# A change to a kernel

A Trainium2 kernel in raw Bass. Each change is traced through the code before it is run; then its result is given, and at the end why.

## The inputs

From the reference program:

~~~python
D_MODEL = 1024
BATCH = 1
SEQ = 256
DEPTH = 2
DEC_BATCH = 8
DEC_SEQ = 8
PAST_LEN = 2048
PAGE_SIZE = 128
D_MIX = D_MODEL
D_A = D_MIX // 2
N_A = 64
H_A = D_A // N_A
D_B = D_MIX - D_A
H_B = 4
DK_B = D_B // H_B
R_W = 64
R_A = 64
R_G = 128
RWKV_COLS = 3 * D_A + R_W + R_A + R_G
MLSTM_COLS = 4 * D_B + 2 * H_B
IN_COLS = RWKV_COLS + MLSTM_COLS
RWKV_SPLITS = [D_A, 2 * D_A, 3 * D_A, 3 * D_A + R_W, 3 * D_A + R_W + R_A]
MLSTM_SPLITS = [2 * D_B, 3 * D_B, 4 * D_B, 4 * D_B + H_B]
CONV_W = 4
CHUNK = 64
D_FF = 2816
ALPHA = (2.0 * DEPTH) ** 0.25
BETA = (8.0 * DEPTH) ** -0.25
LN_EPS = 1e-5
GN_EPS = 64e-5
MH_EPS = 1e-6
kernel_name = 'hymba_rwkv7_mlstm_macaron_deepnorm_step'
~~~

The reference program's inputs, by name, type and shape:

~~~text
x_prompt: float32 [1, 256, 1024]
x_sample: float32 [8, 8, 1024]
state_shift: float32 [2, 8, 1792]
state_wkv: float32 [2, 8, 8, 64, 64]
state_conv: float32 [2, 8, 3, 1024]
state_C: float32 [2, 8, 4, 128, 128]
state_n: float32 [2, 8, 4, 128]
state_m: float32 [2, 8, 4]
ffn1_wg: float32 [2, 1024, 2816]
ffn1_wu: float32 [2, 1024, 2816]
ffn1_wd: float32 [2, 2816, 1024]
ln1_g: float32 [2, 1024]
ln1_b: float32 [2, 1024]
w_in: float32 [2, 1024, 3848]
mu_shift: float32 [2, 1792]
w0: float32 [2, 512]
w2: float32 [2, 64, 512]
a0: float32 [2, 512]
a2: float32 [2, 64, 512]
g2: float32 [2, 128, 512]
k_k: float32 [2, 512]
k_a: float32 [2, 512]
r_k: float32 [2, 8, 64]
gn_g: float32 [2, 512]
gn_b: float32 [2, 512]
conv_w: float32 [2, 4, 1024]
conv_b: float32 [2, 1024]
i_bias: float32 [2, 4]
f_bias: float32 [2, 4]
mh_g: float32 [2, 512]
w_out: float32 [2, 1024, 1024]
ln2_g: float32 [2, 1024]
ln2_b: float32 [2, 1024]
ffn2_wg: float32 [2, 1024, 2816]
ffn2_wu: float32 [2, 1024, 2816]
ffn2_wd: float32 [2, 2816, 1024]
ln3_g: float32 [2, 1024]
ln3_b: float32 [2, 1024]
~~~

## The kernel

This version passes the check below. Parts that the changes do not touch are left out, as marked.

~~~python
import math
from contextlib import ExitStack
import concourse.bass as bass
from concourse import mybir
ALU = mybir.AluOpType
ACT = mybir.ActivationFunctionType
F32 = mybir.dt.float32
F32R = mybir.dt.float32r
AX_X = mybir.AxisListType.X
P = 128
NEG = -1e30
E_HALF = math.exp(-0.5)
class Signal:
    def __init__(self, sem, n, head=0):
        self.sem, self.n, self.head = sem, n, head
    def by(self, L, k):
        return L * self.n + (self.head + k)
def hymba_kernel(nc, I, O):
# ... lines 19 to 22 left out
    T = TP + TS
    HA, NA = I["state_wkv"].shape[2:4]
    HB, DK = I["state_C"].shape[2:4]
# ... lines 26 to 34 left out
    CH = 64
    NPC = TP // CH
    NCH = NPC + 1
    NJ = DA // P
    NRW = 3 * NJ + 2
    NQK = 2 * DB // P
    NIN = NQK + 2 * HB + NRW
# ... lines 42 to 47 left out
    NTT = 3
    TT = [(0, P), (P, P), (2 * P, TS)]
    assert T == 320 and TP == 2 * P and NA == CH == TS and 2 * NA == P == DK and RW == CH and KT == 8 and ST == 8
    RS = 4
    NUP, NDN = 2 * NFF, NFF // 2
    FFN = NUP + 2 * NDN
    U1 = 0
    WI = U1 + FFN
    WO = WI + NIN
    U2 = WO + KT
    NPOS = U2 + FFN
# ... lines 59 to 66 left out
    with ExitStack() as ctx:
        def sb(name, shape, dt=F32):
            return ctx.enter_context(nc.sbuf_tensor(name, shape, dt))
        def signal(name, n, head=0):
            return Signal(ctx.enter_context(nc.semaphore(name)), n, head)
# ... lines 72 to 103 left out
        V_W0, V_A0, V_KK, V_KA, V_RK, V_GG, V_GB, V_MH = (NRW + NJ * i for i in range(8))
# ... lines 105 to 109 left out
        vec = sb("vec", [P, NV1 + NV2])
# ... lines 111 to 116 left out
        scratch = sb("scratch", [P, SCW])
# ... lines 118 to 147 left out
        og = area(0, HB, T)
# ... lines 149 to 180 left out
        uv = area(16584, NCH, NJ, 2, CH)
# ... lines 182 to 222 left out
        PART = [slice(q * CH, (q + 1) * CH) for q in range(2)]
        bank = [ctx.enter_context(nc.psum_tensor(f"bank{i}", [P, 512], F32)) for i in range(8)]
# ... lines 225 to 227 left out
        used = signal("used", NPOS)
# ... lines 229 to 260 left out
        out_ready = signal("out_ready", NIN - NRW)
# ... lines 262 to 291 left out
        kv_ready = signal("kv_ready", 2 * NTT)
        og_ready = signal("og_ready", 1)
        tile_mm = signal("tile_mm", NTT)
        wlog_ready = signal("wlog_ready", NTT)
        wexp_ready = signal("wexp_ready", NTT)
        tile_w = signal("tile_w", NTT)
        num_mm = signal("num_mm", NTT)
        num_ready = signal("num_ready", NTT)
# ... lines 300 to 307 left out
        hvar_ready = signal("hvar_ready", 2)
# ... lines 309 to 315 left out
        score_mm = signal("score_mm", 2 * NCH)
        score_ready = signal("score_ready", 2 * NCH)
        ati_ready = signal("ati_ready", NCH)
        bkh_ready = signal("bkh_ready", 1)
        NLV = [6] * NPC + [3]
        NSTEP = sum(NLV)
        t1_mm = signal("t1_mm", NSTEP - NCH)
        t1_ready = signal("t1_ready", NSTEP)
# ... lines 324 to 330 stand in the diff
        samples_mm = signal("samples_mm", 4)
        s0sum_ready = signal("s0sum_ready", 1)
        r_mm = signal("r_mm", NPC - 1)
# ... lines 334 to 347 left out
        gmean_ready = signal("gmean_ready", NCH)
        gdev_ready = signal("gdev_ready", NCH)
        gvar_ready = signal("gvar_ready", NCH)
# ... lines 351 to 389 left out
        def heads4(b, at=0):
            return b[:, at * NJ * CH:(at + 1) * NJ * CH].rearrange("p (j v) -> p j v", j=NJ)
# ... lines 392 to 457 left out
        def values_of_tile(pe, L, n):
            if n:
                pe.wait_ge(kv_ready.sem, kv_ready.by(L, n))
# ... lines 461 to 468 left out
        def tile_scores(pe, L, n):
            at, rows, _ = tile_views(n)
            if n == 0:
                pe.wait_ge(kv_ready.sem, kv_ready.by(L, 5))
# ... lines 473 to 488 left out
            b, at = (6, h) if h < 3 else (5, 1)
            return bank[b][:, at * (DK + 1):(at + 1) * (DK + 1)]
# ... lines 491 to 497 stand in the diff
                if n == 1:
                    pe.matmul(num_of(h, rows), qh[:, h, 0:rows], Caug[:, h, :], start=False, stop=True)
# ... lines 500 to 504 left out
        def samples_of_heads(pe, L, h):
            if h == 0:
                pe.wait_ge(c0_in.sem, c0_in.by(L, 64))
                pe.wait_ge(tile_w.sem, tile_w.by(L, NTT))
# ... lines 509 to 528 left out
        def left_over(pe, L, u):
            kind, i = LEFT[u]
            b = bank[4 + u % 3]
            if u == 0:
                pe.wait_ge(num_ready.sem, num_ready.by(L, NTT))
# ... lines 534 to 541 left out
            elif kind == "H":
# ... lines 543 to 546 left out
            elif kind == "N":
# ... lines 548 to 553 left out
            last.then_inc(left_mm.sem, 1)
        VALUES, KEYS, RVS, ENDS, MEMS = 1, 1 + NCH, 1 + 2 * NCH, 4 + 2 * NCH, 5 + 2 * NCH
        NSIDE = MEMS + SB // 2
# ... lines 557 to 568 stand in the diff
                c = k - VALUES
                for j in range(NJ):
                    for q, part in enumerate(PART):
# ... lines 572 to 574 left out
            elif k < RVS:
                if k == KEYS:
                    pe.wait_ge(bkh_ready.sem, bkh_ready.by(L, 1))
                for j in range(NJ):
                    last = pe.transpose(b[:, j * P:(j + 1) * P],
                                        bkh[:, j, k - KEYS, :, :].rearrange("p s t -> p (s t)"), ident[:, :])
            elif k < ENDS:
                for n, c in enumerate(RV[k - RVS]):
                    for j in range(NJ):
                        for q in range(2):
                            at = (n * NJ + j) * NA
                            last = pe.matmul(b[PART[1 - q], at:at + NA], scores[PART[1 - q], c, j, q, 0, :],
                                             uv[PART[1 - q], c, j, q, :], start=True, stop=True)
            elif k < MEMS:
# ... lines 589 to 591 left out
            else:
                if k == MEMS:
                    pe.wait_ge(wkv_in.sem, wkv_in.by(L, 64))
                for i in range(2):
                    for jj in range(NJ // 2):
                        at = (i * NJ // 2 + jj) * P
                        last = pe.transpose(b[:, at:at + P], wkv_rows[:, 2 * (k - MEMS) + i, jj, :], ident[:, :])
# ... lines 599 to 614 left out
        def product(pe, L, n):
            lv, c = LEVELS[n]
            pe.wait_ge(x_copied.sem, x_copied.by(L, max(LEVELS.index((lv - 1, c)) + 1, NCH - 1)))
# ... lines 618 to 636 left out
        def scores_of_chunk(pe, L, c):
            if c == 0:
                pe.wait_ge(ab_ready.sem, ab_ready.by(L, 1))
            if c < 2:
                pe.wait_ge(out_ready.sem, out_ready.by(L, NIN - NRW - 2 + 2 * c))
# ... lines 642 to 653 left out
        def own_part_of_y(pe, out, c):
            for j in range(NJ):
                for q, part in enumerate(PART):
                    last = pe.matmul(out[part, j * NA:(j + 1) * NA], scores[:, c, j, q, 1, :], uv[:, c, j, q, :],
                                     start=(j == 0), stop=False, skip_group_check=True)
# ... lines 659 to 665 stand in the diff
                    last = pe.matmul(sums[part, j, :, b * ST:(b + 1) * ST], s0[part, b, j, :],
                                     ar[part, j, NPC, :, b * ST:(b + 1) * ST], start=True, stop=True)
            if j == NJ - 1:
# ... lines 669 to 692 left out
        def samples_memory_after(pe, L, i):
# ... lines 694 to 697 left out
            for q, part in enumerate(PART):
                pe.matmul(bank[4 + j][part, :], uv[:, NPC, j, q, :], bktm[j][q], start=True, stop=False,
# ... lines 700 to 703 left out
                                     decay[part, b, j, :], start=False, stop=(b == SB - 1), skip_group_check=True)
            last.then_inc(ss_mm.sem, 1)
        def recurrence(pe, L):
# ... lines 707 to 713 stand in the diff
                    for j in range(NJ):
                        for q, part in enumerate(PART):
                            last = pe.matmul(bank[0][PART[1 - q], j * NA:(j + 1) * NA], ar[part, j, c, 0, :],
# ... lines 717 to 740 left out
                for j in range(NJ):
                    for q, part in enumerate(PART):
                        last = pe.matmul(bank[0][part, (NJ + j) * NA:(NJ + j + 1) * NA], bkt[c][:, j, q, :],
                                         uv[:, c, j, q, :], start=True, stop=True)
# ... lines 745 to 776 left out
        def tensor_mixers(pe, L):
# ... lines 778 to 789 left out
            pe.wait_ge(score_ready.sem, score_ready.by(L, 2 * NCH))
# ... lines 791 to 814 left out
        def rwkv_tile_previous(act, L, t):
            n = RT[t]
            act.wait_ge(used.sem, used.by(L, WI + t + 1))
# ... lines 818 to 822 left out
            act.activation(seqs(rm[:, n, TP:T])[:, :, 1:ST], seqs(b[:, TP:T])[:, :, 0:ST - 1], ACT.Identity,
                           scale=mu).then_inc(prev_ready.sem, 1)
        def mlstm_tile_out(act, L, t):
            kind, n = MT[t - NRW]
            act.wait_ge(used.sem, used.by(L, WI + t + 1))
            b = bank[t % RS]
            if kind == "v":
                last = act.activation(mv[:, n, :], b[:, 0:T], ACT.Copy)
            elif kind == "o":
                last = act.activation(og[:, n, :], b[:, 0:T], ACT.Copy)
            else:
                act.activation(pq[n][:, LEAD:S0C], b[:, 0:TP], ACT.Copy)
                act.activation(hist(pq[n])[:, :, LEAD:SEG], seqs(b[:, TP:T]), ACT.Copy)
                last = act.activation(ends[:, :, :, n], b[:, TP - ST:T].rearrange("p (s t) -> p s t", t=ST)[
                    :, :, ST - LEAD:ST], ACT.Copy)
            last.then_inc(out_ready.sem, 1)
# ... lines 839 to 862 left out
        def first_exponents(act, L):
# ... lines 864 to 867 left out
            act.activation(e1[:, :, :], cum[:, :, :], ACT.Exp, scale=-E_HALF).then_inc(exp_ready.sem, 1)
        def logarithms(act, L):
# ... lines 870 to 874 left out
            act.activation(kksq[:, :, :], kksq[:, :, :], ACT.Exp, scale=-0.5).then_inc(kk_norm.sem, 1)
        def second_exponents(act, L):
            act.wait_ge(cumx_ready.sem, cumx_ready.by(L, 1))
            act.activation(e2[:, :, :], e2[:, :, :], ACT.Exp, scale=-E_HALF).then_inc(exp_ready.sem, 1)
            act.activation(lw[:, :, :], cum[:, :, :], ACT.Exp, scale=E_HALF).then_inc(exp_ready.sem, 1)
        def copy_gate_columns(act, L):
            act.wait_ge(cols_turned.sem, cols_turned.by(L, 1))
            act.activation(n0[:, :, :], bank[4][:, 64:64 + SB * HB].rearrange("p (b h) -> p b h", b=SB), ACT.Copy)
            for n in range(NTT):
                rows = TT[n][1]
                src = bank[4][0:rows, n * 3 * HB:(n + 1) * 3 * HB].rearrange("p (q h) -> p q h", q=3)
                act.activation(cols[0:rows, n, 0, :], src[:, 0, :], ACT.Copy)
# ... lines 887 to 889 left out
        def copy_keys(act, L, n):
            rows = TT[n][1]
            act.wait_ge(kv_turned.sem, kv_turned.by(L, n + 1))
            for h in range(HB):
                last = act.activation(kt[0:rows, n, h, :], bank[4 + n][0:rows, h * DK:(h + 1) * DK], ACT.Identity,
                                      scale=cols[0:rows, n, 2, h:h + 1])
            if n == 2:
                for h in range(0, HB, 2):
                    last = act.activation(kt[PART[1], 2, h, :], bank[6][PART[1], h * DK:(h + 1) * DK], ACT.Identity,
                                          scale=cols[PART[1], 2, 2, h:h + 1])
            last.then_inc(kv_ready.sem, 1)
        def copy_values(act, L, n):
            rows = TT[n][1]
            act.wait_ge(kv_turned.sem, kv_turned.by(L, NTT + n + 1))
            if n == 2:
                act.activation(va[PART[1], 2, 0:HB:2, 0:DK],
                               bank[5][PART[1], :].rearrange("p (h d) -> p h d", h=HB)[:, 0:HB:2, :], ACT.Copy)
# ... lines 907 to 918 stand in the diff
            if n:
                act.activation(rexp[:, 0:HB * rows], bank[5][:, 0:HB * rows], ACT.Exp)
            act.wait_ge(wlog_ready.sem, wlog_ready.by(L, n + 1))
            act.activation(wexp[0:rows, :, 0:rows], wexp[0:rows, :, 0:rows], ACT.Exp).then_inc(wexp_ready.sem, 1)
        def copy_nums(act, L, n):
            rows = TT[n][1]
            act.wait_ge(num_mm.sem, num_mm.by(L, n + 1))
            if n == 2:
                for q, part in enumerate(PART):
                    last = act.activation(num[0:TS, n, q:HB:2, :], bank[4][part, 0:2 * (DK + 1)].rearrange(
                        "p (h d) -> p h d", h=2), ACT.Copy)
                last.then_inc(num_ready.sem, 1)
                return
            act.activation(num[0:rows, n, 0:3, :], bank[4][0:rows, 0:3 * (DK + 1)].rearrange("p (h d) -> p h d", h=3),
                           ACT.Copy)
            act.activation(num[0:rows, n, 3, :], bank[5][0:rows, 0:DK + 1], ACT.Copy).then_inc(num_ready.sem, 1)
        def head_squares(act, L, g):
# ... lines 936 to 942 stand in the diff
            act.wait_ge(hvar_ready.sem, hvar_ready.by(L, g + 1))
            rows, at = ((P, 0), (TS, 48))[g]
            n = HB * (2 - g)
            act.activation(small[0:rows, at + 24:at + 24 + n], small[0:rows, at + 16:at + 16 + n], ACT.Sqrt).then_inc(
# ... lines 947 to 955 stand in the diff
                chunks_ = RV[k - RVS]
                last = act.activation(yr[:, slot(chunks_[0]):slot(chunks_[-1]) + 1, :, :].rearrange(
                    "p c j v -> p (c j v)"), b[:, 0:len(chunks_) * NJ * NA], ACT.Copy)
            elif k < MEMS:
                for i, (s0_, s1_) in enumerate(END_ROWS):
                    rows = slice(0, (s1_ - s0_) * END_BLOCK)
                    last = act.activation(ctail[rows, i, :], b[rows, i * P:(i + 1) * P], ACT.Copy)
            else:
                i = k - MEMS
                last = act.activation(s0[:, 2 * i:2 * i + 2, :, :].rearrange("p b j v -> p (b j v)"), b[:, :],
                                      ACT.Copy)
            last.then_inc(side_copied.sem, 1)
        def copy_growth(act, L, n):
            lv, c = LEVELS[n]
            act.wait_ge(x_mm.sem, x_mm.by(L, n + 1))
            for q in range(2):
                rows = slice(0, P) if lv < NLV[c] - 1 else PART[1 - q]
                last = act.activation(xx[rows, c, q, :, :].rearrange("p j s -> p (j s)"),
                                      bank[growth_bank(n) + q][rows, 0:NJ * CH], ACT.Copy)
            last.then_inc(x_copied.sem, 1)
        SPREAD = (0, 1, 2, NPC, 3)
        def deviations(act, L, i):
            y = yr[:, slot(SPREAD[i]), :, :]
            act.wait_ge(gmean_ready.sem, gmean_ready.by(L, i + 1))
            for j in range(NJ):
                at = slot(SPREAD[i]) * NJ + j
                act.activation(y[:, j, :], y[:, j, :], ACT.Identity, bias=gnst[:, 0, at:at + 1])
# ... lines 983 to 986 left out
        def copy_memory(act, L, i):
            j = MEMORIES[i]
            act.wait_ge(ss_mm.sem, ss_mm.by(L, i + 2))
            act.activation(wkv_out[:, :, j, :], bank[4 + j][:, :].rearrange("p (b k) -> p b k", b=SB),
                           ACT.Copy).then_inc(sw_ready.sem, 1)
        def scalar_recurrence(act, L, split_hi):
            for c in range(NPC):
                if c == 2:
                    act.wait_ge(samples_mm.sem, samples_mm.by(L, 1))
                    act.activation(s0sum[:, :, :, :].rearrange("p j s t -> p (j s t)"), bank[3][:, :],
                                   ACT.Copy).then_inc(s0sum_ready.sem, 1)
                if c == 3:
                    act.wait_ge(samples_mm.sem, samples_mm.by(L, 3))
                    act.activation(uv[PART[1], NPC, :, 1, :], heads4(bank[3])[PART[1]],
                                   ACT.Copy).then_inc(us_ready.sem, 1)
                act.wait_ge(u_mm.sem, u_mm.by(L, c + 1))
                act.activation(uv[PART[1], c, :, 1, :], heads4(bank[1])[PART[1]], ACT.Copy).then_inc(u_ready.sem, 1)
                if c == 3:
                    act.wait_ge(samples_mm.sem, samples_mm.by(L, 4))
                    act.activation(yr[:, slot(NPC), :, :], heads4(bank[3]), ACT.Copy).then_inc(ys_ready.sem, 1)
                if c:
# ... lines 1008 to 1014 stand in the diff
            act.wait_ge(ss_mm.sem, ss_mm.by(L, 1))
            act.activation(pwkv_out[:, :, :], heads4(bank[1]), ACT.Copy).then_inc(sw_ready.sem, 1)
            deviations(act, L, 4)
            for part in range(2):
                cols_ = slice(0, NPC * NJ) if part == 0 else slice(NPC * NJ, NCH * NJ)
# ... lines 1020 to 1026 left out
            for j in range(NJ):
                act.wait_ge(ya_ready.sem, ya_ready.by(L, j + 1))
                act.activation(xh[:, j, :], ya[:, j, :], ACT.Copy).then_inc(ya_hi.sem, 1)
# ... lines 1030 to 1063 stand in the diff
            return t.rearrange("p j t -> p (j t)")
        def chunks(t):
            return t.rearrange("p j (c t) -> p j c t", t=CH)
        def col(at, j):
            return vec[:, at + j:at + j + 1]
        def level_mask(lv):
            return bcast(lvmask[:, lv, :].rearrange("p (o t) -> p o t", o=1), 1, NJ)
        def presets(dve, L):
            dve.tensor_scalar(omu, vec[:, V_MU:V_MU + NRW], -1.0, 1.0, ALU.mult, ALU.add)
            dve.wait_ge(hist_turned.sem, hist_turned.by(L, 1))
            dve.memset(rm[:, :, 0:1], 0.0)
            mu = vec[:, V_MU:V_MU + NRW].rearrange("p (n o) -> p n o", o=1)
# ... lines 1076 to 1189 left out
        def conv(dve, L, n):
            dve.wait_ge(out_ready.sem, out_ready.by(L, OUT_OF_QK + n + 1))
# ... lines 1192 to 1272 left out
        def head_spreads(dve, L, g):
# ... lines 1274 to 1283 left out
            dve.tensor_scalar(stat(2), stat(2), MH_EPS, None, ALU.add).then_inc(hvar_ready.sem, 1)
# ... lines 1285 to 1292 left out
        def left_over_done(dve, L, u):
# ... lines 1294 to 1303 left out
            elif kind == "H":
                at, rows = TT[i]
                if i == 0:
                    dve.wait_ge(og_ready.sem, og_ready.by(L, 1))
# ... lines 1308 to 1342 left out
        def vector_recurrence(dve, L, split_lo):
            tt, stt = dve.tensor_tensor, dve.scalar_tensor_tensor
            for c in range(NPC):
                if c:
                    dve.wait_ge(r_mm.sem, r_mm.by(L, c))
                    tt(rsb[:, :, :], heads4(bank[0]), yr[:, slot(c), :, :], ALU.add).then_inc(r_ready.sem, 1)
                if c == 3:
                    dve.wait_ge(samples_mm.sem, samples_mm.by(L, 3))
                    dve.tensor_copy(uv[PART[0], NPC, :, 0, :], heads4(bank[3])[PART[0]]).then_inc(us_ready.sem, 1)
# ... lines 1352 to 1354 left out
                dve.tensor_copy(uv[PART[0], c, :, 0, :], heads4(bank[1])[PART[0]]).then_inc(u_ready.sem, 1)
# ... lines 1356 to 1376 left out
                if c == 2:
                    dve.wait_ge(samples_mm.sem, samples_mm.by(L, 2))
                    tt(rsb_s[:, :, :], heads4(bank[3]), yr[:, slot(NPC), :, :], ALU.add).then_inc(rs_ready.sem, 1)
# ... lines 1380 to 1384 left out
            for part, (first, n) in enumerate(((0, NPC), (NPC, 1))):
                dve.wait_ge(gsd_ready.sem, gsd_ready.by(L, part + 1))
                sd = gnst[:, 1, first * NJ:(first + n) * NJ]
                dve.reciprocal(sd, sd)
                dve.drain()
                ys = yr[:, first:first + n, :, :].rearrange("p c j v -> p (c j) v")
                tt(ys, ys, bcast(sd.rearrange("p (n o) -> p n o", o=1), 2, NA), ALU.mult).then_inc(yn_ready.sem, 1)
            dve.wait_ge(yb_hi.sem, yb_hi.by(L, 1))
            tt(xl[:, NJ:KT, :], og[:, :, :], xh[:, NJ:KT, :].bitcast(F32), ALU.subtract).then_inc(yb_split.sem, 1)
# ... lines 1394 to 1407 left out
            mix_lo(dve, L, NJ - 1)
        def copy_tokens(dve, L, c):
            dve.wait_ge(side_mm.sem, side_mm.by(L, VALUES + c + 1))
# ... lines 1411 to 1417 stand in the diff
                if c < NCH:
                    tri = scmask[:, 0 if c < NPC else 1, :, :].rearrange("p (o s) t -> p o (s t)", o=1)
                    for q in range(2):
# ... lines 1421 to 1426 left out
                    dve.wait_ge(qk_ready.sem, qk_ready.by(L, NQK))
                if c:
# ... lines 1429 to 1435 stand in the diff
                if n in LOGS_AT:
                    tile_logs(dve, L, 1 + LOGS_AT.index(n))
                dve.wait_ge(t1_mm.sem, t1_mm.by(L, n - NCH + 1))
                tt(t1[:, c, :, :], heads4(bank[n % 2]), level_mask(lv), ALU.mult).then_inc(t1_ready.sem, 1)
                if n == NCH:
                    copy_tokens(dve, L, NCH - 1)
                if n in PRODUCTS_AT:
                    tile_products(dve, L, PRODUCTS_AT.index(n))
                if n in ADDED_AT:
                    memory_added(dve, L, ADDED_AT.index(n))
# ... lines 1446 to 1450 left out
                if n in MEANS_AT:
                    head_means(dve, L, MEANS_AT.index(n))
                if n in SPREADS_AT:
                    head_spreads(dve, L, SPREADS_AT.index(n))
                if n in SCALED_AT:
                    head_scaled(dve, L, SCALED_AT.index(n))
# ... lines 1457 to 1461 left out
        PRODUCTS_AT = (6, 11, 16)
        ADDED_AT = (8, 13)
# ... lines 1464 to 1470 stand in the diff
            pool.drain()
            pool.affine_select(out=ident[:, :], in_=ident[:, :], compare_op=ALU.not_equal, fill=1.0, base=0,
# ... lines 1473 to 1604 left out
        def pool_mixers(pool, L):
# ... lines 1606 to 1639 left out
            pool.wait_ge(kv_ready.sem, kv_ready.by(L, 2 * NTT))
# ... lines 1641 to 1649 left out
            pool.wait_ge(tile_mm.sem, tile_mm.by(L, NTT))
            for j in range(NJ):
                pool.tensor_tensor(decay[:, :, j, :], bcast(id64[:, :].rearrange("p (o t) -> p o t", o=1), 1, SB),
# ... lines 1653 to 1664 stand in the diff
            pool.wait_ge(hvar_ready.sem, hvar_ready.by(L, 2))
            memory_term(pool, L, 2)
            pool.wait_ge(x_copied.sem, x_copied.by(L, NSTEP))
# ... lines 1668 to 1681 left out
        def each(eng, first, count, body):
            turns = count // RS
            if turns > 1:
                with eng.Fori(0, turns) as i:
                    for u in range(RS):
                        body(first + u, i)
            else:
                for u in range(RS * turns):
                    body(first + u, 0)
            for u in range(RS * turns, count):
                body(first + u, 0)
# ... lines 1693 to 1715 left out
        def _(sp):
            tok = [I["x_prompt"][0, 0:P, :], I["x_prompt"][0, P:2 * P, :],
                   I["x_sample"].rearrange("b t d -> (b t) d")]
            for n, (_, rows) in enumerate(TT):
                sp.dma_start(xrows[0:rows, n, :], tok[n]).then_inc(rows_in[n].sem, 16)
            for L in range(DEPTH):
                def load(p, i, src):
                    slot = slot_of(L, p)
                    dst = raw[:, slot, :].rearrange("p (k n) -> p k n", n=src.shape[-1])
                    if L or p >= RS:
                        sp.wait_ge(lo_ready.sem, lo_ready.by(L, RS * i + p - RS + 1))
                    sp.dma_start(dst, src).then_inc(raw_in[slot].sem, 16)
                def columns(w, col, n=P):
                    return w[bass.ds(L, 1), :, bass.ds(col, n)].rearrange("l (k p) n -> p (l k) n", p=P)
                def ffn(base, wg, wu, wd):
# ... lines 1731 to 1736 left out
                    each(sp, base + RS, NUP - RS, up)
                    first = base + NUP
                    if L == DEPTH - 1 and base == U2:
                        sp.wait_ge(used.sem, used.by(L, WO + KT))
                        for i, name in enumerate(("ln3_g", "ln3_b")):
                            sp.dma_start(last_rows[:, i, :], I[name][L:L + 1, :].broadcast_to([P, DM])).then_inc(
                                last_rows_in.sem, 16)
                    def down(p, i):
                        src = wd[bass.ds(L, 1), bass.ds((i * RS + (p - first)) * 2 * P, 2 * P), 0:4 * P]
                        load(p, i, src.rearrange("l (k p) n -> p (l k) n", p=P))
                    each(sp, first, NDN, down)
                    for n, (k, rows, o, columns_) in enumerate(LAST_DOWN):
                        src = wd[bass.ds(L, 1), k * P:(k + rows) * P, o * P:(o + columns_) * P]
                        load(first + NDN + n, 0, src.rearrange("l (k p) n -> p (l k) n", p=P))
                ffn(U1, I["ffn1_wg"], I["ffn1_wu"], I["ffn1_wd"])
                for t in range(NIN):
                    load(WI + t, 0, columns(I["w_in"], IN_COLUMNS[t]))
                lay = lambda w: w[bass.ds(L, 1)]
                sp.wait_ge(lo_ready.sem, lo_ready.by(L, WO))
                for h in range(HB):
                    sp.dma_start(C0[:, h, :, :], lay(I["state_C"])[:, :, h, :, :].rearrange(
                        "l b d e -> d (l b) e")).then_inc(c0_in.sem, 16)
                sp.wait_ge(side_copied.sem, side_copied.by(L, VALUES))
                sp.dma_start(lay(O["p_shift"]).rearrange("l b (n p) -> (l b n) p", p=P), tail[0:NRW, :]).then_inc(
# ... lines 1761 to 1767 stand in the diff
                    sp.dma_start(lay(O["s_conv"])[:, 4 * i:4 * i + 4].rearrange("l b j (n p) -> (l b j n) p", p=P),
                                 ctail[first:first + 4 * END_BLOCK, i, :]).then_inc(ends_left.sem, 16)
                for h in range(HB):
                    sp.wait_ge(left_done.sem, left_done.by(L, LEFT.index(("C", 4 * (h // 2) + 2 + h % 2)) + 1))
                    sp.dma_start(lay(O["s_C"])[:, :, h, :, :].rearrange("l b d e -> d (l b) e"),
                                 C0[:, h, :, :]).then_inc(c_out.sem, 16)
                sp.wait_ge(c_out.sem, c_out.by(L, 64))
                each(sp, WO, KT, lambda p, i: load(p, i, columns(I["w_out"], (i * RS + (p - WO)) * P)))
                ffn(U2, I["ffn2_wg"], I["ffn2_wu"], I["ffn2_wd"])
            for c, (n, half) in enumerate(END_TILES):
                sp.wait_ge(end_done.sem, c + 1)
# ... lines 1779 to 1782 left out
                sp.dma_start(out, xrows[rows, n, cols_]).then_inc(y_out.sem, 16)
            sp.wait_ge(y_out.sem, 16 * 2 * NTT)
# ... lines 1785 to 1790 left out
        def _(pe):
# ... lines 1792 to 1805 left out
            for L in range(DEPTH):
                def chunk_of_columns(p, i, out):
# ... lines 1808 to 1810 left out
                    last.then_inc(used.sem, 1)
                def early_chunk(p, out):
# ... lines 1813 to 1817 left out
                    last.then_inc(used.sem, 1)
                def first_chunks(base, which, outs):
# ... lines 1820 to 1822 left out
                    for k in range(KT + 1):
# ... lines 1824 to 1830 left out
                        if k:
                            pe.wait_ge(x_ready.sem, x_ready.by(L, before + k))
                            for n in range(LOOK):
                                last = pe.matmul(outs[n], whi[:, slot_of(L, base + n), (k - 1) * P:k * P],
                                                 xl[:, k - 1, :], start=False, stop=(k == KT))
                                if k == KT:
                                    last.then_inc(used.sem, 1)
                def raw_chunks(base, f):
# ... lines 1839 to 1845 left out
                    for k in range(KT + 1):
# ... lines 1847 to 1864 left out
                        if k:
                            pe.wait_ge(x_ready.sem, x_ready.by(L, before + k))
                            for n in range(LOOK):
# ... lines 1868 to 1870 left out
                                if k == KT:
                                    last.then_inc(used.sem, 1)
                def chunk_of_raw(p, i, out):
# ... lines 1874 to 1876 left out
                    last.then_inc(used.sem, 1)
                def first_mixes():
# ... lines 1879 to 1883 left out
                    for k in order:
                        if k < NJ:
                            pe.wait_ge(ya_split.sem, ya_split.by(L, k + 1))
                        for n in range(LOOK):
                            last = three_passes(pe, bank[WO_BANKS[n]][:, 0:T], slot_of(L, WO + n), k * P, xh[:, k, :],
                                                xl[:, k, :], k == order[0], k == order[-1])
                            if k == order[-1]:
                                last.then_inc(used.sem, 1)
# ... lines 1892 to 1903 left out
                def ffn(base, f, which):
# ... lines 1905 to 1935 left out
                    first = base + NUP
                    def down(p, i):
                        pe.wait_ge(lo_ready.sem, lo_ready.by(L, RS * i + p + 1))
                        pe.wait_ge(hl_done.sem, hl_done.by(L, f * NFF + 2 * RS * i + 2 * (p - first) + 2))
# ... lines 1940 to 1947 left out
                        last.then_inc(used.sem, 1)
# ... lines 1949 to 1958 left out
                    for n, (k0, rows, o0, _) in enumerate(LAST_DOWN):
                        pe.wait_ge(lo_ready.sem, lo_ready.by(L, first + NDN + n + 1))
# ... lines 1961 to 1981 left out
                        last.then_inc(used.sem, 1)
# ... lines 1983 to 1990 left out
                def in_tile(t):
                    if t >= RS:
# ... lines 1993 to 1995 left out
                        else:
                            pe.wait_ge(out_ready.sem, out_ready.by(L, e - NRW + 1))
# ... lines 1998 to 2030 left out
        def _(act):
            act.wait_ge(ident_ready.sem, 1)
            act.activation(early, ident[0:1, 0:1], ACT.Copy)
            for L in range(DEPTH):
                def split_hi(p, i=0):
                    slot = slot_of(L, p)
                    act.wait_ge(raw_in[slot].sem, 16 * (i + (L * NPOS + p) // RS + 1))
                    if L or p >= RS:
                        act.wait_ge(used.sem, used.by(L, RS * i + p - RS + 1))
                    act.activation(whi[:, slot, :], raw[:, slot, :], ACT.Copy).then_inc(hi_ready.sem, 1)
# ... lines 2041 to 2044 left out
                def gain_and_bias_hi(which):
                    act.activation(rhi[:, :, T:T + 2], gain_and_bias(which), ACT.Copy).then_inc(gb_hi.sem, 1)
                def raw_hi(first, last, which):
                    g0 = V_LN + which * 2 * KT
                    for o in range(first, last):
                        act.wait_ge(z_ready.sem, z_ready.by(L, which * KT + o + 1))
                        act.activation(rhi[:, o, 0:T], z[:, o, :], ACT.Identity,
                                       scale=vec[:, g0 + o:g0 + o + 1]).then_inc(xh_ready.sem, 1)
                def root_of_variance(which, rstd):
# ... lines 2054 to 2059 left out
                    act.activation(rstd, rstd, ACT.Exp, scale=-0.5).then_inc(rstd_ready.sem, 1)
                def layer_norm(which):
                    root_of_variance(which, rstd)
                    g0 = V_LN + which * 2 * KT
                    for o in range(KT):
                        act.wait_ge(norm_ready.sem, norm_ready.by(L, which * KT + o + 1))
                        act.activation(xh[:, o, :], z[:, o, :], ACT.Identity,
                                       bias=vec[:, g0 + KT + o:g0 + KT + o + 1]).then_inc(xh_ready.sem, 1)
                    for o in range(KT):
                        act.activation(x[:, o, :], z[:, o, :], ACT.Identity,
                                       bias=vec[:, g0 + KT + o:g0 + KT + o + 1]).then_inc(xf_ready.sem, 1)
                def ffn(base, f, which, follow):
                    def up(p, i):
                        split_hi(p + LOOK, i)
                        d = p - base
                        if d % 2:
                            pair = (RS // 2) * i + d // 2
                            act.wait_ge(used.sem, used.by(L, RS * i + p))
# ... lines 2078 to 2091 left out
                    def normed(o):
                        g0 = V_LN + (2 * f - 1) % 3 * 2 * KT
                        act.wait_ge(norm_ready.sem, norm_ready.by(L, (2 * f - 1) * KT + o + 1))
                        act.activation(x[:, o, :], z[:, o, :], ACT.Identity, bias=vec[:, g0 + KT + o:g0 + KT + o + 1],
                                       scale=vec[:, g0 + o:g0 + o + 1]).then_inc(xf_ready.sem, 1)
                    def vectors():
                        act.wait_ge(vec_turned.sem, vec_turned.by(L, 1))
                        act.activation(vec[:, :], bank[0][:, 0:NV1 + NV2], ACT.Copy).then_inc(vec_ready.sem, 1)
                    raw_next = (L, f) == (0, 1)
                    if (L, f) in RAW:
# ... lines 2102 to 2104 left out
                        act.wait_ge(used.sem, used.by(L, base + NUP))
# ... lines 2106 to 2143 left out
                    elif which == 0:
                        layer_norm(which)
                if L == 0:
                    split_hi(0)
                    for k in range(KT):
                        act.wait_ge(x_turned.sem, k + 1)
                        act.activation(xh[:, k, :], bank[k][:, 0:T], ACT.Copy).then_inc(x0_hi.sem, 1)
                        act.activation(x[:, k, :], bank[k][:, 0:T], ACT.Copy).then_inc(x0_ready.sem, 1)
# ... lines 2152 to 2154 left out
                ffn(U1, 0, 0, range(WI, WI + LOOK))
                for t in range(NIN):
                    if t + LOOK < NIN:
                        split_hi(WI + t + LOOK)
# ... lines 2159 to 2162 left out
                        silu_of(act, L, t - 22)
                    if t == 3:
                        act.wait_ge(gates_mm.sem, gates_mm.by(L, 1))
# ... lines 2166 to 2173 stand in the diff
                        act.activation(rm[0:RW, 3 * NJ, :], rm[0:RW, 3 * NJ, :], ACT.Tanh).then_inc(lora_act.sem, 1)
                    if t == 6:
                        lora_out(act, L, 0)
# ... lines 2177 to 2202 left out
            for n, half in END_TILES:
                act.wait_ge(end_turned.sem, NTT * half + n + 1)
                act.activation(end_rows(n, half), bank[END_BANKS[n, half]][:, :], ACT.Identity,
                               bias=token_shift[:, n:n + 1], scale=token_root[:, n:n + 1]).then_inc(end_normed.sem, 1)
        @block.vector
        def _(dve):
            dve.nop().then_inc(up_done.sem, 2)
            dve.nop().then_inc(hl_done.sem, 2)
            def token_halves(half):
                for c in range(NTT):
                    dve.wait_ge(end_turned.sem, NTT * half + c + 1)
                    dve.bn_stats(token_parts[:, c, half, :], bank[END_BANKS[c, half]][:, :])
            for L in range(DEPTH):
# ... lines 2216 to 2220 left out
                def residual(first, last, which, c, b0, done):
                    dve.wait_ge(xf_ready.sem, xf_ready.by(L, which * KT))
                    for o in range(first, last):
                        dve.wait_ge(used.sem, used.by(L, done(o)))
# ... lines 2225 to 2284 left out
                def ffn(base, f, which, follow):
                    def up(p, i):
                        split_lo(p + LOOK, i)
                        d = p - base
                        if d % 2:
                            s = (d // 2) % 2
                            pair = f * NFF + (RS // 2) * i + d // 2
                            dve.wait_ge(used.sem, used.by(L, RS * i + p + 1))
# ... lines 2293 to 2300 left out
                    def up_raw(p, i):
# ... lines 2302 to 2308 left out
                        dve.wait_ge(used.sem, used.by(L, RS * i + p + 1))
# ... lines 2310 to 2515 left out
~~~

## The check

Each version is built for the chip and then run in the instruction-level simulator with its race detector on. The run must end, and the outputs must be finite and agree with the reference within bounds. A version can fail by a data race, a semaphore race, a deadlock, NaN or inf, wrong values, a read of memory that it has not written, or a refusal by the build. The simulator fills memory that was never written with NaN and refuses most reads of bytes that still belong to an earlier tile.

## Change 1, to the kernel above

~~~diff
--- before.py
+++ after.py
@@ -324,7 +324,8 @@
         x_mm = signal("x_mm", NSTEP)
         x_copied = signal("x_copied", NSTEP)
         side_mm = signal("side_mm", 19)
-        side_copied = signal("side_copied", 19)
+        side_copied = signal("side_copied", 19 - (NCH + 1) // 2)
+        tokens_copied = signal("tokens_copied", (NCH + 1) // 2)
         tail_out = signal("tail_out", 32)
         ends_left = signal("ends_left", 48)
         wkv_in = signal("wkv_in", 64)
@@ -491,7 +492,7 @@
         def tile_values(pe, L, n):
             at, rows, _ = tile_views(n)
             if n == 0:
-                pe.wait_ge(kv_ready.sem, kv_ready.by(L, 2 * NTT))
+                pe.wait_ge(side_copied.sem, side_copied.by(L, copied_by_scalar(KEYS)))
             pe.wait_ge(tile_w.sem, tile_w.by(L, n + 1))
             for h in range(HB):
                 pe.matmul(num_of(h, rows), wexp[0:rows, h, 0:rows], va[0:rows, n, h, :], start=True, stop=(n == 0))
@@ -557,12 +558,22 @@
         SIDE_AT = [*range(KEYS), 9, 10, 11, 13, 14, 15, 16, 17, 19, 20, 21, 23, 24]
         assert len(SIDE_AT) == NSIDE
         RV = ((0, 1), (2, 3), (NPC,))
+        def copied_by_scalar(k):
+            return k - (NCH + 1) // 2 if k >= KEYS else 1 + max(0, k - VALUES) // 2
+        def side_bank(k):
+            return bank[5] if VALUES <= k < KEYS and (k - VALUES) % 2 else bank[7]
         def side(pe, L, k):
             if k == 0:
                 pe.wait_ge(kv_ready.sem, kv_ready.by(L, 4))
+            elif VALUES + 2 <= k <= KEYS and (k - VALUES) % 2 == 0:
+                pe.wait_ge(tokens_copied.sem, tokens_copied.by(L, (k - VALUES) // 2))
+            elif k == KEYS:
+                pe.wait_ge(tokens_copied.sem, tokens_copied.by(L, (NCH + 1) // 2))
+            elif k == VALUES + 1:
+                pe.wait_ge(kv_ready.sem, kv_ready.by(L, 2 * NTT))
             else:
-                pe.wait_ge(side_copied.sem, side_copied.by(L, k))
-            b = bank[7]
+                pe.wait_ge(side_copied.sem, side_copied.by(L, copied_by_scalar(k)))
+            b = side_bank(k)
             if k < VALUES:
                 last = pe.transpose(b[0:(SB + 1) * NRW, 0:P], tails[:, :, :].rearrange("p s n -> p (s n)"), ident[:, :])
             elif k < KEYS:
@@ -659,7 +670,7 @@
             return last
         def samples_memory_products(pe, L, j):
             if j == 0:
-                pe.wait_ge(side_copied.sem, side_copied.by(L, NSIDE))
+                pe.wait_ge(side_copied.sem, side_copied.by(L, copied_by_scalar(NSIDE)))
             sums = bank[3][:, :].rearrange("p (j s t) -> p j s t", j=NJ, s=2)
             for b in range(SB):
                 for q, part in enumerate(PART):
@@ -707,7 +718,7 @@
             for c in range(NPC):
                 if c == 0:
                     pe.wait_ge(x_copied.sem, x_copied.by(L, NSTEP))
-                    pe.wait_ge(side_copied.sem, side_copied.by(L, ENDS))
+                    pe.wait_ge(side_copied.sem, side_copied.by(L, copied_by_scalar(ENDS)))
                     rhs = yr[:, slot(0), :, :]
                 else:
                     pe.wait_ge(s_ready.sem, s_ready.by(L, c))
@@ -907,12 +918,15 @@
             act.activation(va[0:rows, n, :, 0:DK], bank[(7, 4, 5)[n]][0:rows, :].rearrange("p (h d) -> p h d", h=HB),
                            ACT.Copy).then_inc(kv_ready.sem, 1)
         def output_gate(act, L):
-            act.activation(og[:, :, :], og[:, :, :], ACT.Sigmoid)
-        def output_gains(act, L):
             act.drain()
-            for h in range(HB):
-                last = act.activation(og[:, h, :], og[:, h, :], ACT.Identity, scale=vec[:, V_MH + h:V_MH + h + 1])
-            last.then_inc(og_ready.sem, 1)
+            act.activation(og[:, 0:HB - 1, :], og[:, 0:HB - 1, :], ACT.Sigmoid)
+            act.wait_ge(used.sem, used.by(L, WI + NIN))
+            act.activation(og[:, HB - 1, :], bank[(NIN - 1) % RS][:, 0:T], ACT.Sigmoid).then_inc(out_ready.sem, 1)
+        def output_gains(act, L, first, last):
+            for h in range(first, last):
+                gained = act.activation(og[:, h, :], og[:, h, :], ACT.Identity, scale=vec[:, V_MH + h:V_MH + h + 1])
+            if last == HB:
+                gained.then_inc(og_ready.sem, 1)
         def tile_weights(act, L, n):
             rows = TT[n][1]
             act.wait_ge(tile_mm.sem, tile_mm.by(L, n + 1))
@@ -936,7 +950,7 @@
             rows, tiles, n, stat, heads, wide = head_views(g)
             act.wait_ge(hmean_ready.sem, hmean_ready.by(L, g + 1))
             if g == 0:
-                act.wait_ge(side_copied.sem, side_copied.by(L, RVS))
+                act.wait_ge(side_copied.sem, side_copied.by(L, copied_by_scalar(RVS)))
             act.activation(hsq[0:rows, 0:n * DK].rearrange("p (h d) -> p h d", d=DK), heads[:, :, 0:DK],
                            ACT.Square).then_inc(hsq_ready.sem, 1)
         def head_roots(act, L, g):
@@ -947,9 +961,13 @@
                 hsd_ready.sem, 1)
         def copy_side(act, L, k):
             act.wait_ge(side_mm.sem, side_mm.by(L, k + 1))
-            b = bank[7]
+            b = side_bank(k)
             if k < VALUES:
                 last = act.activation(tail[:, :], b[0:(SB + 1) * NRW, 0:P], ACT.Copy)
+            elif k < KEYS:
+                for q in range(2):
+                    rows = PART[1 - q]
+                    last = act.activation(uv[rows, k - VALUES, :, q, :], heads4(b)[rows], ACT.Copy)
             elif k < RVS:
                 last = act.activation(bkt[k - KEYS][:, :, :, :].rearrange("p j q n -> p (j q n)"), b[:, :], ACT.Copy)
             elif k < ENDS:
@@ -1008,7 +1026,7 @@
                     deviations(act, L, c - 1)
                 act.wait_ge(y_mm.sem, y_mm.by(L, c + 1))
                 act.activation(yr[:, slot(c), :, :], heads4(bank[2]), ACT.Copy).then_inc(y_ready.sem, 1)
-                if c == 1:
+                if c == 0:
                     act.wait_ge(left_done.sem, left_done.by(L, NLEFT))
                     act.activation(xh[:, NJ:KT, :], og[:, :, :], ACT.Copy).then_inc(yb_hi.sem, 1)
             deviations(act, L, 3)
@@ -1030,34 +1048,35 @@
                 if j == 0:
                     copy_memory(act, L, 3)
         def scalar_mixers(act, L, split_hi):
+            act.drain()
+            output_gains(act, L, 0, 2)
             for n in range(NTT):
                 copy_keys(act, L, n)
             for n in range(NTT):
                 copy_values(act, L, n)
+                if n == 0:
+                    output_gains(act, L, 2, HB)
             act.preload_act_table_set("natural_log_exp_and_others")
             for n in range(NSTEP):
                 if n < NCH:
                     copy_growth(act, L, n)
-                if n in SIDE_AT and not VALUES <= SIDE_AT.index(n) < KEYS:
+                if n in SIDE_AT and SIDE_AT.index(n) not in range(VALUES, KEYS, 2):
                     copy_side(act, L, SIDE_AT.index(n))
                 if n in WEIGHTS_AT:
                     tile_weights(act, L, WEIGHTS_AT.index(n))
                 if n >= NCH:
                     copy_growth(act, L, n)
-                if n == GATE_AT:
-                    output_gate(act, L)
-                if n == GAINS_AT:
-                    output_gains(act, L)
                 if n in NUMS_OUT_AT:
                     copy_nums(act, L, NUMS_OUT_AT.index(n))
                 if n in SQUARES_AT:
                     head_squares(act, L, SQUARES_AT.index(n))
+                if n == SQUARES_AT[0]:
+                    act.preload_act_table_set("sqrt_and_others")
                 if n in ROOTS_AT:
                     head_roots(act, L, ROOTS_AT.index(n))
             scalar_recurrence(act, L, split_hi)
         WEIGHTS_AT = (4, 9, 14)
         NUMS_OUT_AT = (7, 12, 19)
-        GATE_AT, GAINS_AT = 16, 17
         SQUARES_AT = (17, 20)
         ROOTS_AT = (19, 22)
         def flat(t):
@@ -1411,7 +1430,7 @@
             for q in range(2):
                 rows = PART[1 - q]
                 last = dve.tensor_copy(uv[rows, c, :, q, :], heads4(bank[7])[rows])
-            last.then_inc(side_copied.sem, 1)
+            last.then_inc(tokens_copied.sem, 1)
         def vector_mixers(dve, L, split_lo):
             tt = dve.tensor_tensor
             for c in range(NCH + 1):
@@ -1429,7 +1448,7 @@
                     dve.wait_ge(ati_ready.sem, ati_ready.by(L, c))
                     tt(t1[:, c - 1, :, :], ati[:, c - 1, :, :], level_mask(0), ALU.mult).then_inc(t1_ready.sem, 1)
             tile_logs(dve, L, 0)
-            for c in range(NCH - 1):
+            for c in range(0, NCH - 1, 2):
                 copy_tokens(dve, L, c)
             for n in range(NCH, NSTEP):
                 lv, c = LEVELS[n]
@@ -1464,7 +1483,7 @@
         QUERIES_AT = 17
         INTER_AT = 17
         MEANS_AT = (17, 20)
-        SPREADS_AT = (18, 21)
+        SPREADS_AT = (19, 21)
         SCALED_AT = (20, 23)
         def make_identity(pool):
             pool.memset(ident[:, :], 0.0)
@@ -1653,12 +1672,13 @@
                                    bcast(dlast[:, j, NPC:NPC + SB].rearrange("p (b o) -> p b o", o=1), 2, NA),
                                    ALU.mult)
             pool.drain()
-            pool.wait_ge(side_copied.sem, side_copied.by(L, RVS))
+            pool.wait_ge(side_copied.sem, side_copied.by(L, copied_by_scalar(RVS)))
             masked_values(pool, L, 0)
             pool.wait_ge(num_mm.sem, num_mm.by(L, NTT))
             masked_values(pool, L, 1)
             pool.drain()
-            pool.wait_ge(side_copied.sem, side_copied.by(L, MEMS))
+            pool.wait_ge(side_copied.sem, side_copied.by(L, copied_by_scalar(MEMS)))
+            pool.wait_ge(hvar_ready.sem, hvar_ready.by(L, 1))
             memory_term(pool, L, 1)
             pool.wait_ge(left_mm.sem, left_mm.by(L, 10))
             memory_term(pool, L, 3)
@@ -1761,7 +1781,7 @@
                     tail_out.sem, 16)
                 sp.dma_start(lay(O["s_shift"]).rearrange("l b (n p) -> (l b n) p", p=P),
                              tail[NRW:(SB + 1) * NRW, :]).then_inc(tail_out.sem, 16)
-                sp.wait_ge(side_copied.sem, side_copied.by(L, MEMS))
+                sp.wait_ge(side_copied.sem, side_copied.by(L, copied_by_scalar(MEMS)))
                 sp.dma_start(lay(O["p_conv"]).rearrange("l b j (n p) -> (l b j n) p", p=P),
                              ctail[0:END_BLOCK, 0, :]).then_inc(ends_left.sem, 16)
                 for i, first in enumerate((END_BLOCK, 0)):
@@ -2166,8 +2186,10 @@
                         act.activation(gate_parts, bank[4][:, 0:T], ACT.Copy).then_inc(gates_copied.sem, 1)
                     if t < NRW:
                         rwkv_tile_previous(act, L, t)
+                    elif t < NIN - 1:
+                        mlstm_tile_out(act, L, t)
                     else:
-                        mlstm_tile_out(act, L, t)
+                        output_gate(act, L)
                     if t == 2:
                         act.wait_ge(shift_ready.sem, shift_ready.by(L, 2))
                         act.activation(rm[:, 3 * NJ + 1, :], rm[:, 3 * NJ + 1, :], ACT.Sigmoid)
~~~

### Trace

1. The diff, in order.
   - `side_copied` shrinks and `tokens_copied` appears.
   - `tile_values(0)` waits on `side_copied` instead of `kv_ready`.
   - `copied_by_scalar`, `side_bank` and new waits enter `side`, so bank 5 joins bank 7.
   - Two PE waits in the recurrence part are renumbered.
   - The output gate moves into the last input tile and reads PSUM directly. The gains are split in two.
   - `head_squares` is renumbered.
   - `copy_side` gains a branch that writes `uv`.
   - `yb_hi` moves from `c == 1` to `c == 0`.
   - `scalar_mixers` is reordered, with a new table preload for square roots.
   - `copy_tokens` increments `tokens_copied` and runs only for even chunks.
   - `SPREADS_AT` starts at 19.
   - Pool and SP waits are renumbered, and Pool gains one `hvar_ready` wait.
   - The `t == 29` call becomes `output_gate`.

2. Counts. TP = 256 gives NPC = 4 and NCH = 5. VALUES, KEYS, RVS, ENDS, MEMS are 1, 6, 11, 14, 15. NSIDE matches the 19 entries of `SIDE_AT`, so SB = 8. ScalarE copies k = 0, 2, 4 and 6..18, which is 16 increments, equal to 19 - 3. VectorE copies c = 0, 2 before the main loop and c = 4 at `n == NCH`, which is 3. Both agree with the declared totals, so the layer base in `by(L, k)` does not drift.

3. Does `copied_by_scalar(k)` count the ScalarE copies below k? k = 1 gives 1 (k 0). k = 4 gives 2 (k 0, 2). KEYS gives 3 (k 0, 2, 4). RVS gives 8, ENDS 11, MEMS 12, NSIDE 16. All are exact. The unchanged SP wait `side_copied.by(L, VALUES)` is 1, still the tail copy.

4. Bank reuse in `side`, each trip.
   - k = 0 waits `kv_ready` 4, which frees bank 7.
   - k = 1 waits `side_copied` 1 (bank 7, tail read).
   - k = 2 uses bank 5 and waits `kv_ready` 6, after `copy_values(2)` read bank 5.
   - k = 3 waits `tokens_copied` 1 (bank 7).
   - k = 4 waits `side_copied` 2 (bank 5, k = 2 read).
   - k = 5 waits `tokens_copied` 2.
   - k = 6 waits `tokens_copied` 3, so c = 4 has left bank 7.
   - k = 7 waits `side_copied` 4, the KEYS copy, and the rest follow it one by one.

   Each wait names the last reader of its bank. `copy_tokens` reads bank 7 only for c = 0, 2, 4, which is what `side_bank` writes there.

5. Can another matmul overwrite bank 5 before the k = 4 copy? `num_of` puts head 3 in bank 5. `tile_values(0)` now waits `side_copied` 3, which is the k = 4 copy, and that copy follows `copy_values(2)` on ScalarE, so the old `kv_ready` 6 condition is implied. `tile_scores(0)` waits for `kv_ready` 5 only, when `copy_values(2)` may still read bank 5, and `tile_weights` reads bank 5 only `if n`. The bodies of `tile_scores` and the growth bank table are left out; the printed lines show no other early use.

6. Does the new handshake deadlock? PE at k = 3 needs the VectorE copy of c = 0, which needs `side_mm` 2. The c = 2 copy needs `side_mm` 4, issued at k = 3. PE at k = 4 needs ScalarE step 2, which follows growth copies 0..2. ScalarE at step 4 does k = 4 before `tile_weights(0)`. The products of tile 0 come at VectorE n = 6, so PE has issued side 4 (step 4) before `tile_values(0)` can be needed. No cycle shows. Formerly k = 2 already waited for VectorE's c = 0 copy after `tile_logs(0)`, a stricter chain.

7. Writers and readers of `uv`. ScalarE writes `uv[PART[1-q], c, :, q]` for c = 1, 3; the recurrence writes `[PART[0], .., 0]` and `[PART[1], .., 1]`, disjoint from it. Side RVS reads `uv`: PE has waited `side_copied` 8 and earlier `tokens_copied` 3. The writing of odd chunks moves off VectorE; what else lies at 16584 is left out. ScalarE is held by `side_mm`, and PE waited for all ten `score_ready` increments in `tensor_mixers`.

8. The output gate. `used.by(L, WI + NIN)` equals `WI + t + 1` at t = 29, and `bank[29 % 4]` is bank 1, as `mlstm_tile_out` would pick. `out_ready` still gets its sixteenth increment from the instruction that reads the bank. Is tile 29 the gate tile HB - 1? `MT` is left out; the `t - 22` argument of `silu_of` fits keys and queries before the last gates. The sigmoid over `og[:, 0:3]` reads ScalarE's own earlier writes, and `act.drain()` stands between. The sigmoid from PSUM writes fp32 to SBUF, legal for ScalarE.

9. The gains. `scalar_mixers` drains before heads 0, 1; heads 2, 3 come after `copy_values(0)`. Each head is scaled once, and `og_ready` rides on head 3. ScalarE is strict FIFO by the Trainium skill's PSUM page, and the earlier gains stand before it. The number of increments remains 1.

10. Tables. The last `Exp` of `tile_weights` is at n = 14; the square-root set is preloaded after n = 17, before the root at 19. Copies, Identity and Square are cheap members. The Trainium skill's page on activation LUTs lists that set and says the back end places a load where one is needed.

11. The spread move. At n = 19 ScalarE copies growth, side 14 and nums 2, then waits `hvar_ready` 1. VectorE at n = 19 needs `t1_mm` 15 and the squares from ScalarE step 17, nothing after the root. Scaling stays at 20. Pool's added wait on `hvar_ready` 1 follows `side_copied` 12, itself a step 19 copy; no printed VectorE line up to 19 waits on memory term 1. It closes without a cycle.

12. The `yb_hi` move. ScalarE now stops for all of `left_done` after `y_ready` 1, before its own `u_ready` increment of chunk 1. If PE or VectorE handled leftovers after their chunk 1 waits, this would hang. The placement of `left_over` and `left_over_done` is left out, so no cycle can be shown. The data are final at `left_done.by(L, NLEFT)`, and the VectorE subtraction still waits `yb_hi`.

13. Weighing. No printed line gives a certain fault. Riskiest is the reuse of bank 5 for odd token chunks; the `side_copied.by(L, copied_by_scalar(KEYS))` wait in `tile_values` closes it. What remains open is the earlier `left_done` wait and the unseen overlay under `uv`. The forecast is that the version passes.

Verdict before the run: it passes the check (chance of passing: 70 in 100).

### Result

The version passed the check. It also gave the right result on a Trainium2 chip.

## Why change 1 passed

A near version failed with a data race:

~~~text
RaceCondition: Single-core race (core 0)
READ(scratch) without proper synchronization with prior op WRITE(scratch) which is Activation instruction #285, but this READ is only synchronized with Activation instructions through #282.
Prior Instruction I-10095 : ACT Activation wait:S[used]>=95 out=[dt.float32@scratch_set+640:[[27760, 128], [1, 320]]] in=[dt.float32@bank0_set:[[512, 128], [1, 320]], 0, 1, 0] func=ActivationFunctionType.Copy  update:S[out_ready]++1
Current Instruction I-10099 : ACT Activation out=[dt.float32@scratch_set:[[27760, 128], [1, 960]]] in=[dt.float32@scratch_set:[[27760, 128], [1, 960]], 0, 1, 0] func=ActivationFunctionType.Sigmoid 
~~~

From that version to this one:

~~~diff
--- before.py
+++ after.py
@@ -919,4 +919,5 @@
                            ACT.Copy).then_inc(kv_ready.sem, 1)
         def output_gate(act, L):
+            act.drain()
             act.activation(og[:, 0:HB - 1, :], og[:, 0:HB - 1, :], ACT.Sigmoid)
             act.wait_ge(used.sem, used.by(L, WI + NIN))
~~~

The easiest place to break was the gate moved into the last input tile. `mlstm_tile_out` at t = 28 copies bank 0 (28 % 4) into `og[:, 2, :]`. Soon after, `output_gate` runs Sigmoid over `og[:, 0:HB - 1, :]`, which reads those 320 columns. Both are ScalarE instructions. The checker does not accept queue order as ordering for this read after write. That rule comes from the message. The Trainium skill's VectorE page agrees that a same-engine read after write needs more than program order, though what it measured on ScalarE is an accumulator output used as `scale`.

The near version lacked only `act.drain()`. Its message names the pair: I-10095, `wait:S[used]>=95` (WI 66 + 28 + 1), writes `scratch_set+640` from bank 0, and I-10099 reads 960 columns from `scratch_set`. The read was ordered only through Activation #282, while the write is #285. The drain completes the earlier copies before the Sigmoid. The second `act.drain()`, at the head of `scalar_mixers`, stands likewise before `output_gains(act, L, 0, 2)`.

In the old kernel the same Sigmoid ran at `GATE_AT` 16. There ScalarE had likely been ordered through the tensor engine, which waits `out_ready` 16 in `scores_of_chunk` before work that ScalarE waits on.

The new sharing of bank 5 holds through the waits of `side` and `tile_values`.

The trace in hindsight. The forecast was right. Step 8 decided it: the Sigmoid reads "ScalarE's own earlier writes, and `act.drain()` stands between", which is what the near version's run shows to matter. Step 13 ranked bank 5 as riskiest instead; no run shows that wait removed. Step 10 calls Square a "cheap member", while the skill page names only relu, copy, identity and abs as present in every set, so that part lacks support. Steps 5, 7, 8 and 12 leaned on left-out lines: the `tile_scores` body and growth banks, the overlay at 16584, `MT`, and the placement of `left_over`. The pass settles these doubts for the checked run, with no race, deadlock or wrong value. The message also fits tile 29 as the gate tile HB - 1: t = 28 fills head 2.

To carry over. When a ScalarE instruction moves close behind the ScalarE copies whose output it reads, find the drain or semaphore chain between them, because waits between them in the old place may have supplied the ordering; queue order alone did not satisfy the race detector here.
